# A change to a kernel

A Trainium2 kernel in Tile. Each change is traced through the code before it is run; then its result is given, and at the end why.

## The inputs

From the reference program:

~~~python
D_MODEL = 1024
BATCH = 1
SEQ = 1024
DEPTH = 1
GRID_W = 64
CTX_LEN = 256
N_HEADS = 8
HEAD_DIM = 64
ATTN_W = N_HEADS * HEAD_DIM
WIN_ROWS_MAX = 8
WIN_COLS = 16
FOURIER_GROUPS = 4
FOURIER_GROUP_DIM = 64
FOURIER_W = FOURIER_GROUPS * FOURIER_GROUP_DIM
CONV_W = 256
CONV_K = 31
N_BRANCHES = 3
NORM_EPS = 1e-6
IN_SIZES = (ATTN_W,) * 4 + (FOURIER_W,) * 2 + (CONV_W,) * 3 + (D_MODEL,) * N_BRANCHES
IN_W = sum(IN_SIZES)
kernel_name = 'hybrid_natten_fourier_conformer_prefix_block'
_drawn_inputs = setup_inputs
def setup_inputs(seed: int = 0) -> dict:
    key = jax.random.key(seed)
    ks = jax.random.split(key, 20)
    def nrm(k, shape, s):
        return jax.random.normal(k, shape, jnp.float32) * s
    return {
        'x': nrm(ks[0], (BATCH, SEQ, D_MODEL), 1.0),
        'c': nrm(ks[1], (BATCH, D_MODEL), 1.0),
        'ctx': nrm(ks[2], (BATCH, CTX_LEN, D_MODEL), 1.0),
        'c_ctx': nrm(ks[3], (D_MODEL,), 1.0),
        'w_mod': nrm(ks[4], (DEPTH, D_MODEL, 3 * D_MODEL), 0.5 * D_MODEL ** -0.5),
        'b_mod': nrm(ks[5], (DEPTH, 3 * D_MODEL), 0.01),
        'g_pre': 1.0 + nrm(ks[6], (DEPTH, D_MODEL), 0.02),
        'g_post': 1.0 + nrm(ks[7], (DEPTH, D_MODEL), 0.02),
        'w_in': nrm(ks[8], (DEPTH, D_MODEL, IN_W), D_MODEL ** -0.5),
        'rpb': nrm(ks[9], (DEPTH, N_HEADS, 2 * WIN_ROWS_MAX - 1, 2 * WIN_COLS - 1), 0.5),
        'w_four': nrm(ks[10], (DEPTH, FOURIER_W, FOURIER_W), FOURIER_W ** -0.5),
        'conv_dw': nrm(ks[11], (DEPTH, CONV_K, CONV_W), CONV_K ** -0.5),
        'conv_db': nrm(ks[12], (DEPTH, CONV_W), 0.01),
        'conv_ln_g': 1.0 + nrm(ks[13], (DEPTH, CONV_W), 0.02),
        'conv_ln_b': nrm(ks[14], (DEPTH, CONV_W), 0.01),
        'w_pw': nrm(ks[15], (DEPTH, CONV_W, CONV_W), CONV_W ** -0.5),
        'p_attn': nrm(ks[16], (DEPTH, ATTN_W, D_MODEL), ATTN_W ** -0.5),
        'p_four': nrm(ks[17], (DEPTH, FOURIER_W, D_MODEL), FOURIER_W ** -0.5),
        'p_conv': nrm(ks[18], (DEPTH, CONV_W, D_MODEL), CONV_W ** -0.5),
        'w_out': nrm(ks[19], (DEPTH, D_MODEL, D_MODEL), D_MODEL ** -0.5),
    }
def setup_inputs(seed=0):
    import zlib
    import numpy as np
    out = dict(_drawn_inputs(seed))
    spreads = {}
    factors = {'b_mod': 5.172,
     'g_pre': 6.523,
     'g_post': 25.982,
     'rpb': 5.323,
     'conv_db': 50.985,
     'conv_ln_g': 39.654,
     'conv_ln_b': 64.0}
    for name, (base, spread) in spreads.items():
        noise = np.random.default_rng([zlib.crc32(name.encode()), seed]).standard_normal(out[name].shape)
        drawn = base * np.exp(spread * noise) if base else spread * noise
        out[name] = jnp.asarray(drawn.astype(out[name].dtype))
    for name, factor in factors.items():
        out[name] = (out[name] * factor).astype(out[name].dtype)
    return out
~~~

## The kernel

This version passes the check below. Parts that the changes do not touch are left out, as marked.

~~~python
import math
from contextlib import ExitStack
import numpy as np
import concourse.bass as bass
import concourse.tile as tile
from concourse import mybir
from concourse._compat import with_exitstack
from concourse.masks import make_identity
F32 = mybir.dt.float32
F32R = mybir.dt.float32r
BF16 = mybir.dt.bfloat16
AF = mybir.ActivationFunctionType
ALU = mybir.AluOpType
PSUM = bass.MemoryType.PSUM
DRAM = bass.MemoryType.DRAM
P = 128
D = 1024
T = 1024
TC = 256
KT = D // P
EPS = 1e-6
NEG = -1.0e30
GW = 64
ROWS = T // GW
CONV_K = 31
PADL = CONV_K // 2
RPB_R0 = 5
RPB_ROWS = 26
RPB_PITCH = 32
# ... lines 30 to 32 left out
COL_BSH, COL_BSC, COL_GPRE, COL_C, COL_DB, COL_LG, COL_LB, COL_DW = 0, 8, 16, 24, 32, 34, 36, 38
NCOL = COL_DW + 2 * CONV_K
def dap(ap, offset, dims):
    return bass.AP(tensor=ap.tensor, offset=ap.offset + offset, ap=dims)
def f32(ap):
    return ap.bitcast(F32)
@with_exitstack
def block_kernel(ctx: ExitStack, tc: tile.TileContext, x, ctxt, cvec, cctx, wmodt, wgate,
                 rows2, cols, w_in, rpbp, w_four, w_pw, pst, w_out, masks, bdc, bds, dcos, dsin, out):
    nc = tc.nc
    pe, act, dve, pool, sp = nc.tensor, nc.scalar, nc.vector, nc.gpsimd, nc.sync
    def after(later, earlier):
        tc.add_manual_dep(later.ins, earlier.ins.name,
                          mybir.DependencyInfo(mybir.DependencyClass.NoSync, mybir.DependencyReason.DATA),
                          reason="issue order")
    def pools(stack, **kw):
        return stack.enter_context(tc.tile_pool(reuse_waits="tile", **kw))
    dpool = ctx.enter_context(tc.tile_pool(name="dpool", bufs=1, space=DRAM))
    vd = dpool.tile([T + TC, D], F32, name="vd")
    fcd = dpool.tile([8, P, T], F32, name="fcd")
    thd = dpool.tile([16, P, T], F32, name="thd")
    rsd = dpool.tile([1, T], F32, name="rsd")
    wsd = dpool.tile([8, P, 1024], F32, name="wsd")
    cst = ctx.enter_context(tc.tile_pool(name="cst", bufs=1))
    wp = ctx.enter_context(tc.tile_pool(name="wp", bufs=2))
    hstack = ctx.enter_context(ExitStack())
    hp = pools(hstack, name="hp", bufs=1)
    colt = cst.tile([P, NCOL], F32, name="colt")
    sp.dma_start(colt, cols)
    ident = cst.tile([P, P], F32, name="ident")
    make_identity(nc, ident)
    mhalf = cst.tile([P, 1], F32, name="mhalf")
    pool.memset(mhalf, -0.5)
    ones = cst.tile([P, P], F32, name="ones")
    pool.memset(ones, 1.0)
    hb = cst.tile([P, 4], F32, name="hb")
    dve.tensor_scalar(out=hb, in0=colt[:, COL_LG:COL_LG + 4], scalar1=0.5, scalar2=None, op0=ALU.mult)
    hh = [hp.tile([P, T], F32R, tag=f"hh{k}", name=f"hh{k}") for k in range(KT)]
    hl = [hp.tile([P, T], F32R, tag=f"hl{k}", name=f"hl{k}") for k in range(KT)]
    def split(src, hi, lo, lo_eng=None):
        return act.copy(hi, src), (lo_eng or pool).tensor_tensor(out=lo, in0=src, in1=f32(hi), op=ALU.subtract)
    wq = []
    held = []
    state = {"raw": 0, "spl": 0}
    def wreq(ap, k, n, parts=1, lo=None):
        wq.append([ap, k, n, None, None, None, parts, lo])
        return len(wq) - 1
    def emit_raw(i):
        while state["raw"] <= min(i, len(wq) - 1):
            e = wq[state["raw"]]
            t = wp.tile([P, e[1], e[2]], F32, tag="raw", bufs=2, name=f"raw{state['raw']}")
            sp.dma_start(t, e[0])
            e[3] = t
            state["raw"] += 1
    def emit_split(i):
        while state["spl"] <= min(i, len(wq) - 1):
# ... lines 89 to 94 left out
            e[4] = wp.tile([P, e[1], e[2]], F32R, tag="whi", name=f"whi{j}")
            e[5] = wp.tile([P, e[1], e[2]], F32R, tag="wlo", name=f"wlo{j}")
# ... lines 97 to 102 left out
    def wget(i):
        emit_split(i)
        emit_raw(i + 1)
        emit_split(i + 1)
        emit_raw(i + 2)
        return wq[i][4], wq[i][5]
    def wcol(c0, parts=1):
        return wreq(w_in[:, c0:c0 + P].rearrange("(k p) c -> p k c", p=P), KT, P, parts)
    def mm3(ps, wh, wl, mh, ml, start, stop, **kw):
        pe.matmul(ps, wh, mh, start=start, stop=False, **kw)
        pe.matmul(ps, wh, ml, start=False, stop=False, **kw)
        pe.matmul(ps, wl, mh, start=False, stop=stop, **kw)
    def tokens_half(pm, wh, wl, half):
        ps = pm.tile([P, 512], F32, tag="m", name="ps")
        s = slice(half * 512, half * 512 + 512)
        for k in range(KT):
            mm3(ps, wh[:, k], wl[:, k], hh[k][:, s], hl[k][:, s], k == 0, k == KT - 1)
            if k % 2 == 1 and k < KT - 1:
                yield None
        yield ps
    def run(gen):
        ps = None
        for v in gen:
            if v is not None:
                ps = v
        return ps
    def wv(ch, kk):
        return wreq(w_in[kk * 512:(kk + 1) * 512, V0 + ch * 256:V0 + ch * 256 + 256]
                    .rearrange("(k p) c -> p k c", p=P), 4, 256, 2)
    def wdft(m, ch):
        return wreq(m[:, ch * 256:(ch + 1) * 256].rearrange("(k p) c -> p k c", p=P), 4, 256, 2)
# ... lines 134 to 170 left out
    stm = ExitStack()
    p0 = pools(stm, name="p0", bufs=1)
    pz = pools(stm, name="pz", bufs=2)
    pst0 = pools(st, name="pst0", bufs=2, space=PSUM)
    ps0 = pools(st, name="ps0", bufs=1, space=PSUM)
# ... lines 176 to 179 left out
    H = (slice(0, 512), slice(512, 1024))
    def wide(tag, name):
        return wp.tile([P, KT, P], F32, tag=tag, name=name).rearrange("p k c -> p (k c)")
    def row_load(src, tag):
        r = wide("wlo", f"sr_{tag}")[0:1]
        sp.dma_start(r, src)
        return r, p0.tile([P, D], F32, name=f"sb_{tag}")
    def row_act(b, h, ps):
        act.activation(b[:, H[h]], ps, AF.Tanh, scale=0.5)
    def row_end(b, h, ps):
        dve.scalar_tensor_tensor(out=b[:, H[h]], in0=b[:, H[h]], scalar=1.0, in1=ps, op0=ALU.add, op1=ALU.mult)
    def row_half(r, b, h):
        ps = pst0.tile([P, 512], F32, tag="tp", name="ps")
        pe.matmul(ps, ones[0:1, :], r[:, H[h]], start=True, stop=True)
        row_act(b, h, ps)
        row_end(b, h, ps)
    wts = {}
    def load_mod(kt):
        wts[kt] = []
        for s in range(2):
            if kt < 5:
                t = pz.tile([P, D], F32, tag="wmod", name="wt", bufs=NB)
            else:
                t = p0.tile([P, D], F32, tag=f"x{2 * (kt - 5) + s}", name="wt")
            sp.dma_start(t, wmodt[s * D + kt * P:s * D + (kt + 1) * P, :])
            wts[kt].append(t)
    def modulation(kt, row, av, sv, which=(0, 1)):
        m = pz.tile([P, 1], F32, tag="mm", name="m")
        for s in which:
            jk = pz.tile([P, D], F32, tag="junk", name="jk", bufs=1)
            dve.tensor_tensor_reduce(out=jk, in0=wts[kt][s], in1=row, scale=0.5,
                                     scalar=colt[:, 8 * s + kt:8 * s + kt + 1],
                                     op0=ALU.mult, op1=ALU.add, accum_out=m if s else sv[:, kt:kt + 1])
        if 1 in which:
            dve.scalar_tensor_tensor(out=av[:, kt:kt + 1], in0=m, scalar=1.0,
                                     in1=colt[:, COL_GPRE + kt:COL_GPRE + kt + 1], op0=ALU.add, op1=ALU.mult)
    def norm_load(src, i, pl):
        xt = pl.tile([P, D], F32, tag=f"x{i}", name=f"x{i}")
        sp.dma_start(xt, src[i * P:(i + 1) * P, :])
        return xt
    def norm_scale(xt, pl, jp, jtag, eng=None):
        jk = jp.tile([P, D], F32, tag=jtag, name="sq", bufs=1)
        ms = pl.tile([P, 1], F32, tag="ms", name="ms", bufs=3)
        if eng is dve:
            dve.tensor_tensor_reduce(out=jk, in0=xt, in1=xt, scale=1.0 / D, scalar=EPS, op0=ALU.mult,
                                     op1=ALU.add, accum_out=ms)
        else:
            ss = pl.tile([P, 1], F32, tag="ss", name="ss", bufs=3)
            act.activation(jk, xt, AF.Square, accum_out=ss)
            dve.tensor_scalar(out=ms, in0=ss, scalar1=1.0 / D, scalar2=EPS, op0=ALU.mult, op1=ALU.add)
        rs = pl.tile([P, 1], F32, tag="rs", name="rs", bufs=3)
        pool.tensor_tensor(out=rs, in0=ms, in1=mhalf, op=ALU.pow)
        return lambda: dve.tensor_scalar(out=xt, in0=xt, scalar1=rs, scalar2=None, op0=ALU.mult)
    av = cst.tile([P, KT], F32, name="av")
    sv = cst.tile([P, KT], F32, name="sv")
    avc = cst.tile([P, KT], F32, name="avc")
    svc = cst.tile([P, KT], F32, name="svc")
    NB, XK = 11, (4, 5, 6)
    w0 = {}
    c_ps = [[ps0.tile([P, 512], F32, name=f"c{c}_{h}") for h in range(2)] for c in range(3)]
    def w0_load(k):
        w0[k] = [pz.tile([P, 384], F32, tag="w0r", name="wr", bufs=3)]
        sp.dma_start(w0[k][0], w_in[k * P:(k + 1) * P, CA0:CA0 + 384])
    def w0_split(k):
        w0[k] += [pz.tile([P, 384], F32R, tag=f"w0{x}", name=f"w0{x}", bufs=3) for x in "hl"]
        split(*w0[k])
    xT = {}
    def turn(k, h):
        tp = pst0.tile([P, 512], F32, tag="tp", name="tp")
        for i in range(4):
            pe.transpose(tp[:, i * P:(i + 1) * P], xts[h * 4 + i][:, k * P:(k + 1) * P], ident)
        if h == 0:
            if k < 6:
                xT[k] = wide(("raw", "whi", "wlo")[k // 2], f"xT{k}")
            elif k == 6:
                xT[k] = p0.tile([P, D], F32, tag="sq", name="xT6", bufs=1)
            else:
                xT[k] = pz.tile([P, D], F32, tag="wmod", name="xT7", bufs=NB)
        act.copy(xT[k][:, H[h]], tp)
    h32s = {}
    def h_mod(k, h, eng):
        t = h32s[k, h] = pz.tile([P, 512], F32, tag="h32", name="h32", bufs=3)
        src = xT[k][:, H[h]]
        if eng is act:
            act.activation(t, src, AF.Identity, scale=av[:, k:k + 1], bias=sv[:, k:k + 1])
        else:
            dve.tensor_scalar(out=t, in0=src, scalar1=av[:, k:k + 1], scalar2=sv[:, k:k + 1],
                              op0=ALU.mult, op1=ALU.add)
    def h_split(k, h, eng=None):
        split(h32s.pop((k, h)), hh[k][:, H[h]], hl[k][:, H[h]], eng)
    def h_part(k, h, eng=None, meng=act):
        h_mod(k, h, meng)
        h_split(k, h, eng)
    def c_part(k, h):
        _, wh, wl = w0[k]
        for lo in range(2):
            for c in range(3):
                cs = slice(c * P, (c + 1) * P)
                if lo:
                    pe.matmul(c_ps[c][h], wh[:, cs], hl[k][:, H[h]], start=False, stop=k == KT - 1)
                else:
                    pe.matmul(c_ps[c][h], wh[:, cs], hh[k][:, H[h]], start=k == 0, stop=False)
                    pe.matmul(c_ps[c][h], wl[:, cs], hh[k][:, H[h]], start=False, stop=False)
    crow, xrow = row_load(cvec, "c"), row_load(cctx, "x")
    xts = [norm_load(x, i, p0) for i in range(4)]
    load_mod(0)
    w0_load(0)
    xts += [norm_load(x, i, p0) for i in range(4, 8)]
    load_mod(1)
    w0_load(1)
    load_mod(2)
    w0_load(2)
    load_mod(3)
    def scales(i, eng=None):
        return norm_scale(xts[i], p0, p0 if eng is None else pz, "sq" if eng is None else "junk", eng)
    row_half(*crow, 0)
    sc = scales(0)
    row_half(*crow, 1)
    for h in range(2):
        pe.matmul(c_ps[1 + h][1], ones[0:1, :], xrow[0][:, H[h]], start=True, stop=True)
    sc()
    for i in (1, 2):
        scales(i)()
    sc = scales(3)
    modulation(0, crow[1], av, sv, (0,))
    sc()
    modulation(0, crow[1], av, sv, (1,))
    w0_split(0)
    w0_load(3)
    turn(0, 0)
    turn(1, 0)
    h_mod(0, 0, dve)
    sc4 = scales(4, dve)
    h_split(0, 0, dve)
    turn(2, 0)
    sc4()
    sc5 = scales(5)
    sc6 = scales(6, dve)
    turn(3, 0)
    c_part(0, 0)
    turn(4, 0)
    for h in range(2):
        row_act(xrow[1], h, c_ps[1 + h][1])
    sc5()
    sc7 = scales(7)
    turn(5, 0)
    sc6()
    sc7()
    for h in range(2):
        row_end(xrow[1], h, c_ps[1 + h][1])
    turn(6, 0)
    turn(7, 0)
    crow, xrow = crow[1], xrow[1]
    load_mod(4)
    load_mod(5)
    w0_load(4)
    load_mod(6)
    turn(0, 1)
    turn(1, 1)
    h_mod(0, 1, dve)
    modulation(1, crow, av, sv)
    h_split(0, 1)
    w0_split(1)
    turn(2, 1)
    turn(3, 1)
    h_part(1, 0, None, dve)
    c_part(0, 1)
    h_mod(1, 1, dve)
    turn(4, 1)
    h_split(1, 1)
    c_part(1, 0)
    modulation(2, crow, av, sv)
    w0_split(2)
    w0_load(5)
    turn(5, 1)
    h_part(2, 0, dve, dve)
    turn(6, 1)
    c_part(1, 1)
    h_part(2, 1, dve)
    turn(7, 1)
    load_mod(7)
    modulation(3, crow, av, sv)
    for k in range(2, KT):
        if k + 2 < KT:
            modulation(k + 2, crow, av, sv)
        if k + 1 < KT:
            w0_split(k + 1)
        if k + 4 < KT:
            w0_load(k + 4)
        if k == 4:
            emit_raw(1)
        if k == KT - 1:
            emit_split(0)
        for h in range(2):
            if k + 1 < KT:
                h_part(k + 1, h)
            c_part(k, h)
        if k in XK:
            modulation(XK.index(k), xrow, avc, svc)
    for k in range(len(XK), KT):
        modulation(k, xrow, avc, svc)
    sman.close()
    stm.close()
    sb = ExitStack()
# ... lines 384 to 387 left out
    u = [cv.tile([P, T + CONV_K - 1], F32, name=f"u{c}") for c in range(2)]
    cacc = [cva.tile([P, T], F32, name=f"cacc{c}") for c in range(2)]
# ... lines 390 to 392 left out
    def glu(c, h, ca, cb):
        th = gt.tile([P, 512], F32, tag="gth", name="th")
        act.activation(th, cb, AF.Tanh, scale=0.5)
        s = slice(PADL + h * 512, PADL + h * 512 + 512)
        dve.scalar_tensor_tensor(out=u[c][:, s], in0=th, scalar=1.0, in1=ca, op0=ALU.add, op1=ALU.mult)
    dwt = colt[:, COL_DW:COL_DW + 2 * CONV_K]
    dve.tensor_scalar(out=dwt, in0=dwt, scalar1=0.5, scalar2=None, op0=ALU.mult)
    def conv_gen(c):
        for k in range(CONV_K):
            w = dwt[:, c * CONV_K + k:c * CONV_K + k + 1]
            if k == 0:
                dve.tensor_scalar(out=cacc[c], in0=u[c][:, 0:T], scalar1=w,
                                  scalar2=colt[:, COL_DB + c:COL_DB + c + 1], op0=ALU.mult, op1=ALU.add)
            else:
                tc.keep_in_program_order(dve.scalar_tensor_tensor(
                    out=cacc[c], in0=u[c][:, k:k + T], scalar=w, in1=cacc[c], op0=ALU.mult, op1=ALU.add))
            yield
    for h in range(2):
        glu(0, h, c_ps[0][h], c_ps[2][h])
    ca1 = [cv.tile([P, 512], F32, name=f"ca1{h}") for h in range(2)]
    for h in range(2):
        act.copy(ca1[h], c_ps[1][h])
    st.close()
    def conv_all():
        for c in range(2):
            yield from conv_gen(c)
    conv = conv_all()
    def taps(n):
        for _ in range(n):
            next(conv, None)
# ... lines 423 to 426 left out
    kctx = [kcp.tile([P, 2, TC], F32R, name=f"kctx{p}") for p in range(4)]
    bx = ExitStack()
    hcp = pools(bx, name="hcp", bufs=1)
    ch_ = [hcp.tile([P, TC], F32R, name=f"ch{k}") for k in range(KT)]
    cl_ = [hcp.tile([P, TC], F32R, name=f"cl{k}") for k in range(KT)]
    yf = [hcp.tile([P, T], F32, name=f"yf{m}") for m in range(2)]
    fa = pools(bx, name="fa", bufs=1)
    uts = [fa.tile([P, T], F32, tag=f"fold{c}", name=f"ut{c}") for c in range(2)]
# ... lines 435 to 439 left out
    def defer(n, f):
        if now[0] is None:
            f()
        else:
            later.append((now[0] + n, f))
    def put_k(dst, ps, s):
        for h_, (a, b) in enumerate(((0, 64), (64, 0))):
            act.activation(dst[a:a + 64, h_, s], ps[a:a + 64], AF.Copy, scale=0.125)
            def low(h_=h_, a=a, b=b):
                dve.scalar_tensor_tensor(out=dst[b:b + 64, h_, s], in0=ps[a:a + 64], scalar=0.125,
                                         in1=f32(dst[a:a + 64, h_, s]), op0=ALU.mult, op1=ALU.subtract)
            defer(1, low)
    def gate_tile(wi, pmx, tmp, pre, post):
        wh, wl = wget(wi)
        for h in range(2):
# ... lines 455 to 457 left out
            th = tmp.tile([P, 512], F32, tag="gth", name="th")
            act.activation(th, ps, AF.Tanh, scale=0.5)
            s = slice(h * 512, h * 512 + 512)
            def gate(th=th, ps=ps, s=s):
                dve.scalar_tensor_tensor(out=th, in0=th, scalar=1.0, in1=ps, op0=ALU.add, op1=ALU.mult)
                pool.tensor_tensor(out=post(s), in0=pre(s), in1=th, op=ALU.mult)
            defer(1, gate)
            yield
    def col_tile(wi, use):
        wh, wl = wget(wi)
        for h in range(2):
            for v in tokens_half(pm, wh, wl, h):
                if v is not None:
                    use(h, v)
                yield
    def value_part(ch, wi, tiles):
        wh, wl = wget(i_v[ch][wi])
        for t in range(10):
            for kk in range(4):
# ... lines 477 to 481 left out
                mm3(tiles[t // 2][:, t % 2], lh, ll, wh[:, kk], wl[:, kk], k == 0 and t % 2 == 0,
                    k == KT - 1, skip_group_check=True)
            yield
            if wi == 1 and t % 2 == 1:
                for i in range(2):
                    vs = hb2["p"].tile([P, 2, 4, 64], F32R, tag="vs", name="vs")
# ... lines 488 to 492 left out
    def context_keys(p):
        wh, wl = wget(i_kc[p])
        ps = pm.tile([P, 256], F32, tag="m", name="ps")
        for k in range(KT):
            mm3(ps, wh[:, k], wl[:, k], ch_[k], cl_[k], k == 0, k == KT - 1)
            if k == 3:
                yield
        put_k(kctx[p], ps, slice(0, TC))
        yield
    def dft_part(ch, i, eo):
        wh, wl = wget(i_dft[ch][i])
        eo.append(pm.tile([P, 2, 256], F32, tag="m", name="eo"))
# ... lines 505 to 511 left out
        for m in range(2):
            pse, pso = eo[0][:, m], eo[1][:, m]
            es = b2.tile([P, 256], F32, tag="es", name="es")
# ... lines 515 to 523 left out
    def put_th(row):
        def use(h, v):
            th = gt.tile([P, 512], F32, tag="gth", name="th")
            act.activation(th, v, AF.Tanh, scale=0.5)
            sp.dma_start(thd[row][:, h * 512:h * 512 + 512], th)
        return use
    hb2 = {}
    def main_b():
# ... lines 532 to 534 left out
        for ch in range(2):
            tiles = [pm.tile([P, 2, 256], F32, tag="m", name="ps") for _ in range(5)]
# ... lines 537 to 549 left out
    def adv(n):
        for _ in range(n):
            next(main, None)
            tap["acc"] += tap["rate"]
            while tap["acc"] >= 1.0:
                tap["acc"] -= 1.0
                taps(1)
# ... lines 557 to 563 left out
    for k in range(KT):
        adv(1)
        tp = pt_.tile([P, 256], F32, tag="t", name="tp")
        for i in range(2):
            pe.transpose(tp[:, i * P:(i + 1) * P], cts[i][:, k * P:(k + 1) * P], ident)
        h32 = cz.tile([P, 256], F32, tag="h32", name="h32")
        act.activation(h32, tp, AF.Identity, scale=avc[:, k:k + 1], bias=svc[:, k:k + 1])
        split(h32, ch_[k], cl_[k])
    cxs.close()
# ... lines 573 to 577 left out
    def half_load(src, shape, tag, bp, b2, rtag=None):
        r = b2.tile(shape, F32, tag=rtag or f"cr{tag}", name=f"r_{tag}", bufs=2 if rtag else 1)
        sp.dma_start(r, src)
        hi = bp.tile(shape, F32R, name=f"h_{tag}")
        lo = bp.tile(shape, F32R, name=f"l_{tag}")
        split(r, hi, lo)
        return hi, lo
# ... lines 585 to 587 left out
    ef, of, alt = [], [], []
    def fold(c):
        ut = uts[c]
        e32 = b2.tile([P, 512], F32, tag="e32", name="e32", bufs=1)
        o32 = b2.tile([P, 512], F32, tag="o32", name="o32", bufs=1)
# ... lines 593 to 597 left out
        eh, el = bp.tile([P, 512], F32R, name=f"eh{c}"), bp.tile([P, 512], F32R, name=f"el{c}")
        oh, ol = bp.tile([P, 512], F32R, name=f"oh{c}"), bp.tile([P, 512], F32R, name=f"ol{c}")
# ... lines 600 to 603 left out
    def fold_alt(c):
        ut = uts[c]
        df = b2.tile([P, 512], F32, tag="e32", name="df", bufs=1)
        a32 = b2.tile([P, 2], F32, tag="a32", name="a32")
        pool.tensor_copy(a32[:, 0:1], ut[:, 512:513])
        dve.tensor_tensor(out=df, in0=ut[:, 0:T:2], in1=ut[:, 1:T:2], op=ALU.subtract)
        dve.tensor_reduce(out=a32[:, 1:2], in_=df, axis=mybir.AxisListType.X, op=ALU.add)
        ah, al = bp.tile([P, 2], F32R, name=f"ah{c}"), bp.tile([P, 2], F32R, name=f"al{c}")
        split(a32, ah, al)
        alt.append((ah, al))
# ... lines 614 to 618 left out
    for si, (bh_, bl_) in enumerate(((bch, bcl), (bsh, bsl))):
        for k in range(2):
            ps = pt_.tile([P, 256], F32, tag="t", name="ps")
            mm3(ps, bh_, bl_, wfh[:, k], wfl[:, k], True, True)
            hi = fa.tile([P, 256], F32R, name=f"wch{si}{k}")
            lo = fa.tile([P, 256], F32R, name=f"wcl{si}{k}")
# ... lines 625 to 628 left out
    for si, (f, nm) in enumerate(((ef, "a"), (of, "b"))):
        fh = fa.tile([P, 4, 256], F32R, tag="fold0" if si else "foldbh", name=f"{nm}h")
        fl = fa.tile([P, 4, 256], F32R, tag="fold1" if si else "foldbl", name=f"{nm}l")
        for n in range(4):
            ps = pt_.tile([P, 256], F32, tag="t", name="ps")
# ... lines 634 to 642 left out
    for m in range(2):
        ps = pt_.tile([P, 2], F32, tag="t", name="ps")
# ... lines 645 to 647 left out
        ed = bp.tile([P, 3], F32, name=f"ed{m}")
        act.copy(ed[:, 0:2], ps)
        act.activation(ed[:, 2:3], ps[:, 0:1], AF.Copy, scale=-1.0)
        edge.append(ed)
        adv(2)
# ... lines 653 to 669 left out
    WJ = (24, 32, 32, 24)
    CJ = (0, 8, 24, 40)
    MJ = (0, 1, 1, 2)
    mk = a1.tile([P, 6, 384], BF16, name="mk")
    pool.dma_start(mk, masks)
    raws = {}
    def bias_base(p, a, h_, ty):
        t = a1.tile([P, 12, 32], F32, tag=f"braw{h_}{ty}", name="braw")
        off = (2 * p + h_) * RPB_ROWS * RPB_PITCH + (RPB_R0 - 4 * a) * RPB_PITCH - 8 * ty
        sp.dma_start(t.rearrange("p a b -> p (a b)"),
                     dap(rpbp, off, [[RPB_PITCH, 8], [1, 16], [1, 384]]))
        raws[h_, ty] = t
    for h_ in range(2):
# ... lines 683 to 685 left out
    def k_tile(p):
        kst = a1.tile([P, 2, T], F32R, tag="kst", name="kst", bufs=2)
        wh, wl = wget(i_k[p])
        for h in range(2):
            for v in tokens_half(pm, wh, wl, h):
                if v is not None:
                    put_k(kst, v, slice(h * 512, h * 512 + 512))
                yield
        kv[p] = [kst, [], None]
    def q_tile(p):
        wh, wl = wget(i_q[p])
        for h in range(2):
            qd = a1.tile([P, 2, 2, 4, P], F32R, tag="qd", name="qd", bufs=3)
# ... lines 699 to 702 left out
                def put(h_, a, b, v=v, qd=qd):
                    src = v[a:a + 64].rearrange("p (r j c) -> p j r c", r=8, j=4)
                    def dst(q0, hl_):
                        return qd[q0:q0 + 64, hl_, h_, :, ::-1].rearrange("p j (r c) -> p j r c", r=8)
                    act.copy(dst(a, 0), src)
                    def low():
                        pool.tensor_copy(dst(b, 0), f32(dst(a, 0)))
                        dve.tensor_tensor(out=dst(a, 1), in0=src, in1=f32(dst(a, 0)), op=ALU.subtract)
                        dve.tensor_tensor(out=dst(b, 1), in0=src, in1=f32(dst(a, 0)), op=ALU.subtract)
                    defer(1, low)
# ... lines 713 to 716 left out
        vc = a1.tile([P, 2, 256], F32R, tag="vc", name="vc", bufs=2)
# ... lines 718 to 722 left out
    def main_l():
        yield from k_tile(0)
        yield from q_tile(0)
        yield from col_tile(i_s[3][1], put_th(11))
        yield from k_tile(1)
# ... lines 728 to 732 left out
    o32_ = bp.tile([P, P], F32, name="o32_")
    pool.memset(o32_, 1.0 / 256.0)
    omat = bp.tile([P, P], F32R, name="omat")
    act.copy(omat, o32_)
    yc = [bp.tile([P, T], F32, name=f"yc{m}") for m in range(2)]
    vs8 = bp.tile([P, 8], F32, name="vs8")
    halves = [slice(h * 512, h * 512 + 512) for h in range(2)]
    def split_ln(src):
        hi = b2.tile([P, 512], F32R, tag="lnh", name="hi", bufs=4)
        lo = b2.tile([P, 512], F32R, tag="lnl", name="lo", bufs=4)
        split(src, hi, lo)
        return hi, lo
    cs = [[split_ln(cacc[c][:, s]) for c in range(2)] for s in halves]
    sqs = [[], []]
    for h, s in enumerate(halves):
        adv(2)
        mean = pt_.tile([P, 512], F32, tag="sw", name="mean")
        for c in range(2):
            for i in range(2):
                pe.matmul(mean, omat, cs[h][c][i], start=(c + i == 0), stop=(c + i == 2))
        for c in range(2):
            dve.tensor_tensor(out=cacc[c][:, s], in0=cacc[c][:, s], in1=mean, op=ALU.subtract)
            t = b2.tile([P, 512], F32, tag="lnq", name="t")
            act.activation(t, cacc[c][:, s], AF.Square)
            sqs[h].append(split_ln(t))
    for h in range(2):
        adv(4)
        pv_ = psc.tile([P, 4, 2], F32, tag="sc", name="pv_")
        for t in range(4):
            ts_ = slice(t * P, (t + 1) * P)
            for c in range(2):
                for i in range(2):
                    pe.matmul(pv_[:, t], sqs[h][c][i][:, ts_], omat[:, 0:2], start=(c + i == 0), stop=(c + i == 2))
        dve.tensor_scalar(out=vs8[:, 4 * h:4 * h + 4], in0=pv_[:, :, 0], scalar1=EPS, scalar2=None, op0=ALU.add)
    rs8 = bp.tile([P, 8], F32, name="rs8")
    pool.tensor_tensor(out=rs8, in0=vs8, in1=mhalf[:, 0:1].to_broadcast([P, 8]), op=ALU.pow)
    sp.dma_start(rsd.rearrange("o (t p) -> p (o t)", p=P), rs8)
    rsb = bp.tile([P, T], F32, name="rsb")
    sp.dma_start(rsb, dap(rsd[0:1, 0:1], 0, [[0, P], [1, T]]))
    adv(7)
    zz = []
    for h, s in enumerate(halves):
        zz.append([])
        for c in range(2):
            z = cacc[c][:, s]
            dve.tensor_tensor(out=z, in0=z, in1=rsb[:, s], op=ALU.mult)
            th = b2.tile([P, 512], F32, tag="lnt", name="th")
            act.activation(th, z, AF.Tanh, scale=hb[:, c:c + 1], bias=hb[:, 2 + c:3 + c])
            dve.tensor_scalar(out=z, in0=z, scalar1=colt[:, COL_LG + c:COL_LG + c + 1],
                              scalar2=colt[:, COL_LB + c:COL_LB + c + 1], op0=ALU.mult, op1=ALU.add)
            dve.scalar_tensor_tensor(out=z, in0=th, scalar=1.0, in1=z, op0=ALU.add, op1=ALU.mult)
            zz[h].append(split_ln(z))
    for h, s in enumerate(halves):
        adv(4)
        for m in range(2):
            ms = slice(m * P, (m + 1) * P)
            ps = psw.tile([P, 512], F32, tag="sw", name="ps")
            for c in range(2):
                mm3(ps, pwh[:, c, ms], pwl[:, c, ms], *zz[h][c], c == 0, c == 1)
            act.activation(yc[m][:, s], ps, AF.Copy, scale=0.5)
            if h == 1:
                sp.dma_start(fcd[6 + m], yc[m])
# ... lines 795 to 800 left out
    attn = [aop.tile([P, T], F32, tag="attn", name="attn0", bufs=2)]
    a2 = pools(ats, name="a2", bufs=2)
    def s_tile(d):
        wh, wl = wget(i_s[d][2])
        for h in range(2):
            for v in tokens_half(pm, wh, wl, h):
                if v is not None:
                    th = a2.tile([P, 512], F32, tag="gth", name="th")
                    act.activation(th, v, AF.Tanh, scale=0.5)
                    sp.dma_start(thd[d][:, h * 512:h * 512 + 512], th)
                yield
    th3 = []
    def ga_tile(p):
        if p == 3:
            wh, wl = wget(i_ga[p])
            for h in range(2):
# ... lines 817 to 819 left out
                th = a2.tile([P, 512], F32, tag="th3", name="th3")
                act.activation(th, ps, AF.Tanh, scale=0.5)
                defer(1, lambda th=th, ps=ps: dve.scalar_tensor_tensor(
                    out=th, in0=th, scalar=1.0, in1=ps, op0=ALU.add, op1=ALU.mult))
# ... lines 824 to 828 left out
    FILL = {"k": k_tile, "q": q_tile, "s": s_tile, "g": ga_tile}
    live = {}
    def bias_add(p, a, j, h_):
        W = WJ[j]
        bias = a2.tile([P, 12, W], F32, tag="bias", name="bias")
        pool.tensor_tensor(out=bias, in0=raws[h_, min(j, 1)][:, :, 0:W],
                           in1=mk[:, a * 3 + MJ[j], 0:12 * W].rearrange("p (r w) -> p r w", w=W), op=ALU.add)
        live["bias", h_] = bias
        if j % 3 == 0 and (p, a) != (3, 1):
            bias_base(p + a, 1 - a, h_, j // 3)
    def scores(p, a, j, h_):
        kst, qds, vc = kv[p]
        W, C = WJ[j], CJ[j]
        n = 12 * W
        r0 = 4 * a
        if h_ == 0:
            vt = a2.tile([P, 3, 256], F32R, tag="vt", name="vt", bufs=2)
            for g in range(3):
                sp.dma_start(f32(vt[0:4 * W, g]),
                             dap(vd[0:1, 0:1], ((r0 + 4 * g) * GW + C) * D + p * 256,
                                 [[GW * D, 4], [D, W], [1, 256]]))
            live["vt", p, a, j] = vt
            live["sc"] = psc.tile([P, 2, 256], F32, tag="sc", name="pcs")
        pcs = live["sc"][:, h_]
        pw_ = psw.tile([P, n], F32, tag="sw", name="pw_")
        mov = kst[:, h_].rearrange("p (r c) -> p r c", c=GW)[:, r0:r0 + 12, C:C + W]
        qh = qds[a][:, 0, h_, j]
        ql = qds[a][:, 1, h_, j]
        pe.matmul(pcs, qh, kctx[p][:, h_], start=True, stop=False)
        pe.matmul(pcs, ql, kctx[p][:, h_], start=False, stop=True)
        pe.matmul(pw_, qh, mov, start=True, stop=False)
        pe.matmul(pw_, ql, mov, start=False, stop=True)
        live["ps", p, a, j, h_] = pcs, pw_
    def exps(p, a, j, h_):
# ... lines 863 to 865 left out
        mx = a2.tile([P, 2], F32, tag="mx", name="mx", bufs=3)
        dve.tensor_reduce(out=mx[:, 0:1], in_=pcs, axis=mybir.AxisListType.X, op=ALU.max)
        sb_ = a2.tile([P, n], F32, tag="sb", name="sb_")
        dve.tensor_tensor_reduce(out=sb_, in0=pw_, in1=bias.rearrange("p r w -> p (r w)"), scale=1.0,
                                 scalar=mx[:, 0:1], op0=ALU.add, op1=ALU.max, accum_out=mx[:, 1:2])
        nm = a2.tile([P, 1], F32, tag="nm", name="nm", bufs=3)
        dve.tensor_scalar(out=nm, in0=mx[:, 1:2], scalar1=-1.0, scalar2=None, op0=ALU.mult)
        pr = a2.tile([P, n + TC], F32, tag="pr", name="pr", bufs=3)
        sums = a2.tile([P, 2], F32, tag="sums", name="sums", bufs=3)
# ... lines 875 to 877 left out
    def norm(p, a, j, h_):
        pr, sums = live["pr", p, a, j, h_]
        rc = a2.tile([P, 1], F32, tag="rc", name="rc", bufs=3)
        dve.tensor_tensor(out=rc, in0=sums[:, 0:1], in1=sums[:, 1:2], op=ALU.add)
        dve.reciprocal(rc, rc)
        dve.tensor_scalar(out=pr, in0=pr, scalar1=rc, scalar2=None, op0=ALU.mult)
    def bands(j):
        return ((P, 0, 5),) if WJ[j] == 32 else ((4 * WJ[j], 0, 3), (P, 3, 5))
    def turn(p, a, j, h_):
        n, kw = 12 * WJ[j], 4 * WJ[j]
        pr, _ = live.pop(("pr", p, a, j, h_))
        tp = ppt.tile([P, 8, P], F32, tag="tp", name="tp")
        for b in range(5):
            src = pr[:, b * kw:(b + 1) * kw] if b < 3 else pr[:, n + (b - 3) * P:n + (b - 2) * P]
            pe.transpose(tp[0:(kw if b < 3 else P), b], src, ident)
        pt = a2.tile([P, 5, 2, P], F32R, tag="pt", name="pt")
        for q, b0, b1 in bands(j):
            act.copy(pt[0:q, b0:b1, 0], tp[0:q, b0:b1])
        live["pt", p, a, j, h_] = pt, tp
    def turn_lo(p, a, j, h_):
        pt, tp = live["pt", p, a, j, h_]
        for q, b0, b1 in bands(j):
            dve.tensor_tensor(out=pt[0:q, b0:b1, 1], in0=tp[0:q, b0:b1], in1=f32(pt[0:q, b0:b1, 0]),
                              op=ALU.subtract)
    def weighted(p, a, j, h_):
        vc = kv[p][2]
        kw = 4 * WJ[j]
        vt, (pt, _) = live["vt", p, a, j], live.pop(("pt", p, a, j, h_))
        if h_ == 0:
            live["pv"] = ppv.tile([P, 2, 2, P], F32, tag="pv", name="pv")
        o = live["pv"][:, h_].rearrange("p a b -> p (a b)")
        for b in range(5):
            vv = vt[0:kw, b, h_ * P:(h_ + 1) * P] if b < 3 else vc[:, b - 3, h_ * P:(h_ + 1) * P]
            mv = pt[0:(kw if b < 3 else P), b].rearrange("p a b -> p (a b)")
            pe.matmul(o, vv, mv, start=(b == 0), stop=(b == 4))
        live["o", p, a, j, h_] = o
    def swap(p, a, j, h_):
        if h_ == 0:
            live["t"] = (a2.tile([P, 256], F32, tag="pvs", name="s_"), a2.tile([P, 256], F32, tag="pvt", name="t_"))
        lo_, hi_ = ((64, 0), (0, 64))[h_]
        act.copy(live["t"][0][hi_:hi_ + 64], live["o", p, a, j, h_][lo_:lo_ + 64])
    def join(p, a, j, h_):
        s_, t_ = live["t"]
        o = live.pop(("o", p, a, j, h_))
        hi_ = (0, 64)[h_]
        dve.tensor_tensor(out=t_[hi_:hi_ + 64], in0=o[hi_:hi_ + 64], in1=s_[hi_:hi_ + 64], op=ALU.add)
        if h_ == 0:
            return
        dst = attn[p].rearrange("p (r c) -> p r c", c=GW)[:, 8 * a:8 * a + 8, 16 * j:16 * j + 16]
        pool.tensor_tensor(out=dst, in0=t_[:, 0:P][:, ::-1].rearrange("p (r c) -> p r c", c=16),
                           in1=t_[:, P:2 * P][:, ::-1].rearrange("p (r c) -> p r c", c=16), op=ALU.add)
# ... lines 929 to 931 left out
    def fill_pair(p):
        for what in plan[p]:
            yield from FILL[what[0]](int(what[1]))
    units = [(p, a, j, h_) for p in range(4) for a in range(2) for j in range(4) for h_ in range(2)]
    NU = len(units)
    cur, left = iter(()), 0
    bias_add(*units[0])
    for i in range(NU + 4):
        n = i % 16
        if n == 0:
            for _ in cur:
                pass
            if i < NU:
                cur, left = fill_pair(i // 16), 8 * len(plan[i // 16])
                if i > 0:
                    attn.append(aop.tile([P, T], F32, tag="attn", name=f"attn{i // 16}", bufs=2))
# ... lines 948 to 952 left out
        def at(lag, f):
            if 0 <= i - lag < NU:
                f(*units[i - lag])
# ... lines 956 to 981 left out
    mgt = [mp.tile([P, 4, T], F32, name=f"mg{i}") for i in range(2)]
# ... lines 983 to 988 left out
    def tmp(name):
        return d2.tile([P, 512], F32, tag="tmp", name=name)
    def slot(i, name):
        return gp.tile([P, T], F32R, tag=f"g{i}", name=name)
# ... lines 993 to 999 left out
    MG = (6, 5, 4, 7, 3, 2, 1, 0)
    ts = {}
    def parts(k):
        return [[f32(v) for v in bop[i][k]] for i in ((1, 1), 1, (2, 1), (2, 2))]
    def h_sums(k):
        (b11, l11), (b12, l12), _, (b22, l22) = parts(k)
        for n in (1, 2, 3, 0):
            i = 4 * k + (n - 1) % 4
            ts[n, k] = mg[MG[i // 2]][:, H[i % 2]]
        t0, t1, t2, t3 = (ts[n, k] for n in range(4))
        dve.tensor_tensor(out=t0, in0=b12, in1=l12, op=ALU.add)
        pool.tensor_tensor(out=t2, in0=b22, in1=l22, op=ALU.add)
        dve.tensor_tensor(out=t1, in0=t0, in1=b11, op=ALU.subtract)
        dve.tensor_tensor(out=t1, in0=t1, in1=l11, op=ALU.subtract)
        pool.tensor_tensor(out=t3, in0=t2, in1=t0, op=ALU.subtract)
        dve.tensor_tensor(out=t2, in0=t2, in1=t1, op=ALU.subtract)
    def h_last(k):
        b21, l21 = parts(k)[2]
        t2 = ts[4, k] = ts[2, k]
        pool.tensor_tensor(out=t2, in0=b21, in1=t2, op=ALU.subtract)
        pool.tensor_tensor(out=t2, in0=t2, in1=l21, op=ALU.add)
    def h_split(n, *ks):
        for k in ks:
            split(ts[n, k], *bop[n][k], pool if n == 4 else dve)
    ops = {}
    NP = len(pairs)
    def wtile(nm):
        return [wp.tile([P, KT, P], F32R, tag=t, name=nm) for t in ("whi", "wlo")]
    def put(n, name, src, hl_, j):
        dst = [v[:, 4 * j:4 * j + 4] for v in hl_]
        split(src, *dst, dve)
        ops[n, name] = dst
    def blocks(n):
        if n >= NP:
            c0, c1 = ((n - NP + 4 * i) * P for i in range(2))
            return (mgt[0][:, :, c0:c0 + P], mgt[1][:, :, c0:c0 + P],
                    mgt[0][:, :, c1:c1 + P], mgt[1][:, :, c1:c1 + P])
        r0, r1 = (wq[i][3] for i in pairs[n][2])
        return r0[:, 0:4], r0[:, 4:8], r1[:, 0:4], r1[:, 4:8]
    def prep_a(n):
        if n < NP:
            emit_raw(pairs[n][2][1])
        a11, a12, _, _ = blocks(n)
        c0 = wtile(f"c0{n}")
        put(n, "a11", a11, c0, 0)
        put(n, "a12", a12, c0, 1)
    def wsum(n, i):
        a11, a12, a21, a22 = blocks(n)
        i0, i1, op = ((a21, a22, ALU.add), (ops.get((n, 0)), a11, ALU.subtract), (a11, a21, ALU.subtract),
                      (a12, ops.get((n, 1)), ALU.subtract))[i]
        t = swp.tile([P, 512], F32, tag="sw", name=f"w{i}")
        t = t.rearrange("p (k c) -> p k c", k=4)
        (pool if n else dve).tensor_tensor(out=t, in0=i0, in1=i1, op=op)
        ops[n, i] = t
    def prep_b(n, which=(0, 1)):
        if 0 in which:
            ops[n, "c1"] = [slot(12 + i, f"c1{n}").rearrange("p (k c) -> p k c", k=8) for i in range(2)]
        for i in which:
            put(n, f"s{i + 1}", ops[n, i], ops[n, "c1"], i)
    def prep_c(n):
        c2 = wtile(f"c2{n}")
        put(n, "s3", ops[n, 2], c2, 0)
        put(n, "s4", ops[n, 3], c2, 1)
    def prep_d(n):
        c3 = (slot(14, f"c3{n}") if n < NP else hp.tile([P, T], F32R, tag="hh7", name=f"c3{n}"))
        c3 = c3.rearrange("p (k c) -> p k c", k=8)
        c3 = c3[:, 0:4], c3[:, 4:8]
        put(n, "a22", blocks(n)[3], c3, 0)
        if n < NP:
            emit_raw(pairs[n][2][1] + 2)
    def product(ps, n, a, b, start):
        ah, al = ops[n, a]
        for k in range(4):
            mm3(ps, ah[:, k], al[:, k], *(bop if n < NP else wop)[b][k], start and k == 0, k == 3, skip_group_check=True)
    def bank(name):
        return pm.tile([P, 512], F32, tag="m", name=name)
    def snap(n, ps, eng, name):
        t = tmp(name) if n < NP else d3.tile([P, 512], F32, name=name, **(dict(tag="tmp", bufs=2) if name == "s5" else dict(tag="c")))
        if eng is act:
            act.copy(t, ps)
        else:
            dve.tensor_copy(t, ps)
        return t
    def emit_th(row, h, src):
        th = d2.tile([P, 512], F32, tag="th", name="th", bufs=2)
        act.activation(th, src, AF.Tanh, scale=0.5)
        sp.dma_start(row[:, H[h]], th)
    def emit_gate(n, i, h, src):
# ... lines 1088 to 1092 left out
        if kind == "a":
            act.activation(mg[d + i][:, s], src, AF.Tanh, scale=0.5)
        elif kind == "s":
            emit_th(thd[d + i], h, src)
        else:
            th = d2.tile([P, 512], F32, tag="th", name="th", bufs=2)
            act.activation(th, src, AF.Tanh, scale=0.5)
            dve.scalar_tensor_tensor(out=th, in0=th, scalar=1.0, in1=src, op0=ALU.add, op1=ALU.mult)
            pool.tensor_tensor(out=mg[d + i][:, s], in0=mg[d + i][:, s], in1=th, op=ALU.mult)
            sp.dma_start(fcd[d + i][:, s], mg[d + i][:, s])
    def add(n, eng, a, b, name):
        t = tmp(name) if n < NP else a
        eng.tensor_tensor(out=t, in0=a, in1=b, op=ALU.add)
        return t
    px = {}
    pend = []
    def step(n, what):
        if what == "p1":
            px[n, "x"] = bank("x")
            product(px[n, "x"], n, "a11", (1, 1), True)
            px[n, "s1"] = snap(n, px[n, "x"], act, "s1")
        elif what == "p2":
            y = bank("y")
            product(y, n, "a12", (2, 1), True)
            emit_gate(n, 0, 0, add(n, dve, px[n, "s1"], y, "c11"))
        elif what == "p5":
            px[n, "z"] = bank("z")
            product(px[n, "z"], n, "s1", 1, True)
            px[n, "s5"] = snap(n, px[n, "z"], act, "s5")
        elif what == "p6":
# ... lines 1123 to 1139 left out
    def reg(i, h):
        emit_th(thd[12 + i], h, run(tokens_half(pm, *wf[i], h)))
# ... lines 1142 to 1174 left out
    def stack_load():
        for k in range(8):
            for t, s in zip((hh, hl), H):
                sp.dma_start(f32(t[k][:, H[0]]), fcd[k][:, s])
    def stack_in(*ks):
        for k in ks:
            gh.append(slot(order[2 * k], f"gh{k}"))
            gl.append(slot(order[2 * k + 1], f"gl{k}"))
        for t, s in zip((hh, hl), H):
            for k in ks:
                split(f32(t[k][:, H[0]]), gh[k][:, s], gl[k][:, s], dve)
    def go(n, *what):
        for w in what:
            step(n, w)
# ... lines 1189 to 1245 left out
    def hw(i, name):
        return hp.tile([P, T], F32, tag=hslot[i], name=name)
    wr = {}
    def load_blocks(j):
        for b in range(4):
            wr[b, j] = hw(2 * b + j, f"wr{b}{j}")
            r0 = (b // 2) * 512 + j * 256
            sp.dma_start(wr[b, j].rearrange("p (k c) -> p k c", k=2),
                         w_out[r0:r0 + 256, (b % 2) * 512:(b % 2) * 512 + 512].rearrange("(k p) c -> p k c", p=P))
    def wt(n, j, eng):
        i0, i1 = ((1, 0), (3, 4), (3, 1), (2, 5))[n]
        wr[4 + n, j] = wr[1, j] if n == 2 else hw((8, 10, None, 6)[n] + j, f"wt{n}{j}")
        eng.tensor_tensor(out=wr[4 + n, j], in0=wr[i0, j], in1=wr[i1, j], op=ALU.subtract)
    def wstore(n):
        for j in range(2):
            sp.dma_start(wsd[2 * n + j], wr[4 + n, j])
    WB = (0, 2, 4, 5, 6, 3, 7)
    WK = ((1, 1), (2, 1), 1, 2, 3, (2, 2), 4)
    WD = ((2, 3), (6, 7), (0, 1), (10, 11), (4, 5), (12, 13), (8, 9),
          (8, 9), (6, 7), (10, 11), (14, 15), (0, 1), (2, 3), (4, 5))
    WL = {8: 0, 9: 1, 10: 2, 11: 3, 12: 4}
    wop = {k: [None] * 4 for k in WK}
    wld = {}
    def wload(i):
        b, j = WB[i // 2], i % 2
        r0 = (b // 2) * 512 + j * 256
        t = wld[i] = (gp.tile([P, T], F32, tag=f"g{WL[i]}", name=f"wl{i}") if i in WL else
                      wp.tile([P, T], F32, tag="raw", name=f"wl{i}", bufs=2))
        sp.dma_start(t.rearrange("p (k c) -> p k c", k=2),
                     w_out[r0:r0 + 256, (b % 2) * 512:(b % 2) * 512 + 512].rearrange("(k p) c -> p k c", p=P)
                     if b < 4 else wsd[2 * (b - 4) + j].rearrange("p (k c) -> p k c", k=2))
    def wsplit(i, lo=None):
        b, j = WB[i // 2], i % 2
        v = [hp.tile([P, T], F32R, tag=hslot[t], name=f"wo{i}") if i < 7 else slot(t, f"wo{i}") for t in WD[i]]
        split(wld[i] if i in wld else wr[b, j], *v, lo or dve)
        for k in range(2):
            wop[WK[i // 2]][2 * j + k] = tuple(t[:, H[k]] for t in v)
    csil = cst.tile([P, KT], F32, name="csil")
    cth = cst.tile([P, KT], F32, name="cth")
# ... lines 1285 to 1287 left out
    def gw_load(k):
        if k < 8:
            t = gws[k] = hw((12, 13, 15)[k % 3], "gw")
            sp.dma_start(t, wgate[k * P:(k + 1) * P, :])
    def gate_rows(k):
        if k == 0:
            act.activation(cth, colt[:, COL_C:COL_C + KT], AF.Tanh, scale=0.5)
            dve.scalar_tensor_tensor(out=csil, in0=cth, scalar=1.0, in1=colt[:, COL_C:COL_C + KT],
                                     op0=ALU.add, op1=ALU.mult)
            dve.tensor_scalar(out=gacc, in0=gws[0], scalar1=csil[:, 0:1], scalar2=None, op0=ALU.mult)
        else:
            dve.scalar_tensor_tensor(out=gacc, in0=gws[k], scalar=csil[:, k:k + 1], in1=gacc,
                                     op0=ALU.mult, op1=ALU.add)
            if k > 0:
                gw_load(k + 2)
    def grow_load():
        for i in range(2):
            grow.append(hw(12 + i, "grow"))
            sp.dma_start(grow[i], dap(rows2, i * D, [[0, P], [1, D]]))
    def gate_end():
        ggb = gate["ggb"] = hw(15, "ggb")
        for s in H:
            ps = bank("ps")
            pe.matmul(ps, ones, gacc[:, s], start=True, stop=True)
            dve.scalar_tensor_tensor(out=ggb[:, s], in0=ps, scalar=0.5, in1=grow[0][:, s], op0=ALU.mult, op1=ALU.add)
            pool.tensor_tensor(out=ggb[:, s], in0=ggb[:, s], in1=grow[1][:, s], op=ALU.mult)
    thq = {}
    def th_load(d):
        for h in range(2):
            for b in (1, 2):
                t = thq[d, b, h] = tmp("th") if b == 1 else swp.tile([P, 512], F32, tag="sw", name="th")
                sp.dma_start(t, thd[d + 8 * (b == 1)][:, H[h]])
# ... lines 1320 to 1371 left out
    WS = {(4, 0): (0,), (4, 1): (1,), (5, 0): (2,), (5, 1): (3,), (6, 0): (4,), (6, 1): (5,), (7, 0): (6,)}
# ... lines 1373 to 1379 left out
    ssum = cst.tile([P, 16], F32, name="ssum")
    yrow, vrow = {}, {}
    def flush():
        while pend:
            emit_out(*pend.pop(0))
    xts = {}
    def x_load(n):
        for i in range(2):
            t = xts[n, i] = wp.tile([P, D], F32, tag="raw", name="xt", bufs=2)
            r = (n - NP + 4 * i) * P
            sp.dma_start(t, x[r:r + P, :])
    def emit_out(n, i, h, src):
# ... lines 1392 to 1395 left out
        sq = d3.tile([P, 512], F32, tag="tmp", name="sq", bufs=2)
        act.activation(sq, src, AF.Square, accum_out=ss)
        if first:
            v = vrow[t] = d3.tile([P, 1], F32, tag="v", name="v", bufs=4)
# ... lines 1400 to 1404 left out
        if (i, h) == (1, 0):
            y = yrow[t, h] = d3.tile([P, 512], F32, tag="c", name="y")
            dve.tensor_tensor(out=y, in0=src, in1=ggb[:, H[h]], op=ALU.mult)
        elif (n, i, h) == (NP + 3, 0, 1):
            y = yrow[t, h] = swp.tile([P, 512], F32, tag="sw", name="y")
# ... lines 1410 to 1417 left out
        rs = d3.tile([P, 1], F32, tag="rs", name="rs", bufs=2)
        pool.tensor_tensor(out=rs, in0=v, in1=mhalf, op=ALU.pow)
        xt = xts[n, i]
        def end(h, eng=dve):
            s = H[h]
            y = yrow[t, h]
            if eng is dve:
                dve.scalar_tensor_tensor(out=xt[:, s], in0=y, scalar=rs, in1=xt[:, s], op0=ALU.mult, op1=ALU.add)
            else:
                act.activation(y, y, AF.Identity, scale=rs)
                pool.tensor_tensor(out=xt[:, s], in0=xt[:, s], in1=y, op=ALU.add)
            sp.dma_start(out[t * P:(t + 1) * P, s], xt[:, s])
# ... lines 1430 to 1512 left out
def _masks():
    m = np.full((P, 6, 384), NEG, np.float32)
    for a in range(2):
        for jt, (j, W, C) in enumerate(((0, 24, 0), (1, 32, 8), (3, 24, 40))):
            v = m[:, a * 3 + jt, :12 * W].reshape(8, 16, 12, W)
            for r in range(8):
                rs = min(max(8 * a + r - 4, 0), ROWS - 8) - 4 * a
                for c in range(16):
                    cs = min(max(16 * j + c - 8, 0), GW - 16) - C
                    v[7 - r, 15 - c, rs:rs + 8, cs:cs + 16] = 0.0
    return m
def _constants():
    n = np.arange(512)
    ph = 2.0 * np.pi * ((n[:, None] * n[None, :]) % 1024) / 1024.0
    d = np.arange(64)
    pd = 2.0 * np.pi * ((d[:, None] * d[None, :]) % 64) / 64.0
    bc, bs = np.zeros((P, P)), np.zeros((P, P))
    for i in range(2):
        s = slice(64 * i, 64 * i + 64)
        bc[s, s], bs[s, s] = np.cos(pd) / 256.0, np.sin(pd) / 256.0
    return [a.astype(np.float32) for a in (bc, bs, np.cos(ph), np.sin(ph))]
def kernel(**inputs):
# ... lines 1535 to 1537 left out
    def col(v, n):
        return v.reshape(n, P).T
# ... lines 1540 to 1557 left out
    for name, a in arrays.items():
        a = np.ascontiguousarray(a)
        feed[f"in_{name}_dram"] = a
        aps.append(nc.dram_tensor(f"in_{name}_dram", a.shape, mybir.dt.from_np(a.dtype), kind="ExternalInput").ap())
    o = nc.dram_tensor("out_0_dram", (T, D), F32, kind="ExternalOutput").ap()
# ... lines 1563 to 1567 left out
~~~

## The check

Each version is built for the chip and then run in the instruction-level simulator with its race detector on. The run must end, and the outputs must be finite and agree with the reference within bounds. A version can fail by a data race, a semaphore race, a deadlock, NaN or inf, wrong values, a read of memory that it has not written, or a refusal by the build. The simulator fills memory that was never written with NaN and refuses most reads of bytes that still belong to an earlier tile. Tile gives a tile its slot at its first write; tiles of one tag take their slots in the order in which the code first writes them, while other ready work may be reordered; a deadlock over slots is found when the kernel is built. The race detector takes semaphore waits and drains, with what follows from them, as order. Queue order serves between TensorE's matmuls and transposes, except in the row-tile case below; on another engine it does not order a compute instruction's write after an earlier compute instruction's read, whatever the distance. It also counts as data races, when nothing orders them, two engines on one PSUM bank and 32-partition quadrant, reads included; two matmuls from different row tiles of one tiling mode into one bank and quadrant; and two Pool instructions in which different Q7 cores both read or both write the same 16 partitions, the cores being counted from each operand's start partition. A wait on an engine's compute instruction covers its earlier compute instructions. Most reads of SBUF or PSUM bytes last written under another tensor's name are refused, padding included.

## Change 1, to the kernel above

~~~diff
--- before.py
+++ after.py
@@ -280,7 +280,7 @@
                 else:
                     pe.matmul(c_ps[c][h], wh[:, cs], hh[k][:, H[h]], start=k == 0, stop=False)
                     pe.matmul(c_ps[c][h], wl[:, cs], hh[k][:, H[h]], start=False, stop=False)
-    crow, xrow = row_load(cvec, "c"), row_load(cctx, "x")
+    crow = row_load(cvec, "c")
     xts = [norm_load(x, i, p0) for i in range(4)]
     load_mod(0)
     w0_load(0)
@@ -295,8 +295,6 @@
     row_half(*crow, 0)
     sc = scales(0)
     row_half(*crow, 1)
-    for h in range(2):
-        pe.matmul(c_ps[1 + h][1], ones[0:1, :], xrow[0][:, H[h]], start=True, stop=True)
     sc()
     for i in (1, 2):
         scales(i)()
@@ -318,18 +316,15 @@
     turn(3, 0)
     c_part(0, 0)
     turn(4, 0)
-    for h in range(2):
-        row_act(xrow[1], h, c_ps[1 + h][1])
     sc5()
     sc7 = scales(7)
     turn(5, 0)
     sc6()
     sc7()
-    for h in range(2):
-        row_end(xrow[1], h, c_ps[1 + h][1])
     turn(6, 0)
     turn(7, 0)
-    crow, xrow = crow[1], xrow[1]
+    crow = crow[1]
+    xrow = p0.tile([P, D], F32, name="sb_x")
     load_mod(4)
     load_mod(5)
     w0_load(4)
@@ -358,8 +353,14 @@
     h_part(2, 1, dve)
     turn(7, 1)
     load_mod(7)
+    xraw = p0.tile([P, D], F32, tag="x6", name="xraw")
+    sp.dma_start(xraw, dap(cctx, 0, [[0, P], [1, D]]))
     modulation(3, crow, av, sv)
     for k in range(2, KT):
+        if k == 3:
+            act.activation(xrow, xraw, AF.Tanh, scale=0.5)
+        if k == 4:
+            dve.scalar_tensor_tensor(out=xrow, in0=xrow, scalar=1.0, in1=xraw, op0=ALU.add, op1=ALU.mult)
         if k + 2 < KT:
             modulation(k + 2, crow, av, sv)
         if k + 1 < KT:
~~~

### Trace

1. Hunks in order.
 - Load line: `row_load(cctx, "x")` goes. With it go one `wp` tile of tag "wlo" (`sr_x`), one SP DMA, and the early `p0.tile` named `sb_x`.
 - Two matmuls `ones[0:1, :] x xrow[0]` into banks `c_ps[1][1]` and `c_ps[2][1]` go.
 - The two `row_act` and two `row_end` calls on those banks go. `crow = crow[1]` stays, and `xrow` becomes a fresh `p0` tile [128, 1024] F32 with the old name `sb_x`.
 - After `load_mod(7)`: new tile `xraw`, `p0` tag "x6", filled by an SP DMA from `dap(cctx, 0, [[0, P], [1, D]])`.
 - In the k loop: ACT Tanh of `xraw` into `xrow` at k=3; DVE `(xrow + 1) * xraw` into `xrow` at k=4.

2. Value of `xrow`. Before: the ones matmul put the row r on every partition, `row_act` made tanh(0.5 r), and `row_end` made (tanh + 1) * r. Now the DMA with partition step 0 and count 128 puts r[0..1023] on every partition. ACT makes tanh(0.5 r), and DVE makes (that + 1) * r. It is the same formula, with `scale=0.5` again taken up by `scale=0.5` in `modulation`. No half is missed, as both instructions cover all 1024 columns.

3. Shape and bounds of the source. Does `cctx` hold 1024 contiguous floats? The removed `sp.dma_start(r, src)` filled a [1, 1024] tile from it, and each array passes through `np.ascontiguousarray`. `dap` adds to `ap.offset`, so it reads elements 0..1023, in bounds. The array setup in `kernel` is partly left out, but the old destination fixes the size. `grow_load` builds a descriptor of the same form. The Trainium skill's DMA page allows a source to repeat as a broadcast, and requires only the destination to name each element once; here it names 128 x 1024 distinct ones. The destination's dim 0 is the 128 partitions.

4. Who holds tag "x6", which has `bufs=1`? The first is `norm_load(x, 6, p0)`. `load_mod(kt)` for kt >= 5 uses x{2*(kt-5)+s}: kt=5 takes x0 and x1, kt=6 takes x2 and x3, kt=7 takes x4 and x5. None takes x6. `xT[6]` uses "sq" and `xT[7]` uses "wmod". Thus the printed sequence on x6 is xts[6], then xraw.

5. Is `xts[6]` dead when `xraw` is first written? Its readers are `scales(6, dve)`, the in-place `sc6()`, and `turn(k, h)` with h=1 (tiles 4..7), for k=0..7. The last is `turn(7, 1)`, which is written before `load_mod(7)` and before the new DMA. No later line of this stage reads xts[6]; `xts = {}` belongs to the output stage. The slot release waits on the PE transposes and the DVE accesses. Tag x4 has the same set of accessors (load DMA, DVE, PE) and is refilled one line earlier by `load_mod(7)`. A write over unread bytes is closed by Tile's release of xts[6], which depends on all its accessors.

6. Can the SP queue lock up? The `xraw` DMA stands behind the two DMAs of `load_mod(7)`, which wait for `turn(7, 1)` as well, since that turn also reads tiles 4 and 5. What does `turn(7, 1)` need? It needs a "tp" slot (2, freed by `act.copy`), and `xT[7]`, already placed by `turn(7, 0)`. Tag "wmod" holds 10 tiles from kt=0..4 plus xT7 = 11 = NB. No DMA issued after xraw is needed for it. The next SP work is `w0_load(6)` at k=2, which waits for w0[3]'s release after `c_part(3, ...)` in trip k=3. Is xraw ahead of it, so that ACT at k=3 is not waiting for something behind w0_load(6)? Yes: the xraw line precedes the loop. Even if DMAs are reordered, xraw does not depend on c_part(3). No cycle.

7. ACT at trip k=3. `act.activation(xrow, xraw)` waits for the xraw DMA only. `sb_x` has one tile, so it has no earlier owner. ACT's following instructions, the `h_part(4, h)` modulation and high copies, are delayed at most by that DMA, which depends on older PE work.

8. First trips and reads of `xrow`. k=2: no touch. k=3: Tanh writes it. k=4: the DVE line stands at the top of the trip; then, at the bottom, `k in XK` is true and `modulation(0, xrow, avc, svc)` reads the finished row. k=5 and k=6 run modulations 1 and 2; then `range(3, 8)` runs 3..7. All eight come after the k=4 write and before `stm.close()`. `wts[0..7]` still stand: wmod is not reused and x0..x5 hold kt=5..7. Does DVE reading its own result need a wait? The Trainium skill says the DRAIN does not make a same-engine read-after-write safe. Here `xrow` and `xraw` are Tile tiles accessed by ordinary instructions, so the semaphore for each true dependency is generated: ACT to DVE, DVE to DVE and DMA to both.

9. Operand rules for the DVE line. `in0=xrow` and `in1=xraw` are both SBUF, fp32, start partition 0, with an immediate scalar. The output over `in0` is elementwise at equal addresses. The start quadrants agree, so the hang condition for two SBUF inputs is not met. The Tanh is SBUF to SBUF with an immediate scale.

10. PSUM after the removals. Banks `c_ps[1][1]` and `c_ps[2][1]` lose two early writers and their ACT and DVE readers. Who now writes them first? `c_part(0, 1)`: its high-by-high matmul has `start=k == 0`, hence True, and it clears the bits and overwrites. No accumulation relied on the removed matmuls. The waits that left were PE on ACT and DVE reads of these banks; with the reads gone, nothing remains for them to guard. `c_part(0, 0)` uses the h=0 banks, untouched.

11. Tag "wlo", two slots. Formerly sr_c, sr_x, xT4, xT5; now sr_c, xT4, xT5, then the first `wlo` weight tile. xT4 takes the free slot, and xT5 needs sr_c released after `row_half(*crow, 1)`, long before. At k=7 `emit_split(0)` needs a slot whose reader `h_part(4, ...)` ran in trip 3. Its body is partly left out, but the tag order is plain. Could a partial read of sr_c's bytes be met through xT4 or xT5? Each half is written whole by `act.copy(xT[k][:, H[h]], tp)` before `h_mod(k, h)` reads it.

12. Names and space. `row_half(*crow, h)` still sees the pair (r, b) before `crow = crow[1]`. The old `xrow[1]` has no use left. `sb_x` keeps its 4 KiB per partition, and `xraw` shares x6 at the same [P, D] F32 size, so `p0` does not grow.

13. Weighing. No fault was met. The riskiest new access is the DMA into slot x6 while transposes may still read the normalised x tile. The placement after `turn(7, 1)`, with the tile release, closes it. Next is the order of the `xrow` writes at k=3 and k=4 against the first modulation at the end of k=4, which also holds. The expectation is a pass, with small residual doubt over left-out lines.

Verdict before the run: it passes the check (chance of passing: 92 in 100).

### Result

The version passed the check.

## Why change 1 passed

A near version deadlocked:

~~~text
DeadlockException: Deadlock detected!
Tile wt_320 (needed by I-321, InstDMACopy from kernel.py::204) is waiting for a slot of tag 'wmod' of pool 'pz' (bufs=11); all of that tag's slots are held by wt_135, wt_137, wt_149, wt_151, wt_155, wt_157, wt_161, wt_163, wt_318, xT7_313, xraw_315.
If the tiles on a line above must be live at the same time, raise bufs= for their tag or give some of them another tag.
  line 1563, in kernel: with tile.TileContext(nc) as tc:
~~~

From that version to this one:

~~~diff
--- before.py
+++ after.py
@@ -325,6 +325,4 @@
     turn(7, 0)
     crow = crow[1]
-    xraw = pz.tile([P, D], F32, tag="wmod", name="xraw", bufs=NB)
-    sp.dma_start(xraw, dap(cctx, 0, [[0, P], [1, D]]))
     xrow = p0.tile([P, D], F32, name="sb_x")
     load_mod(4)
@@ -356,7 +354,10 @@
     turn(7, 1)
     load_mod(7)
+    xraw = p0.tile([P, D], F32, tag="x6", name="xraw")
+    sp.dma_start(xraw, dap(cctx, 0, [[0, P], [1, D]]))
     modulation(3, crow, av, sv)
-    act.activation(xrow, xraw, AF.Tanh, scale=0.5)
     for k in range(2, KT):
+        if k == 3:
+            act.activation(xrow, xraw, AF.Tanh, scale=0.5)
         if k == 4:
             dve.scalar_tensor_tensor(out=xrow, in0=xrow, scalar=1.0, in1=xraw, op0=ALU.add, op1=ALU.mult)
~~~

The easiest break is where the broadcast row lives. Tag "wmod" has `NB` = 11 slots. `load_mod(0)` to `load_mod(4)` first-write 10 tiles and `xT[7]` is the eleventh. The kt=0 weights cannot leave early: `modulation(0, xrow, avc, svc)` reads them at the end of trip k=4.

The near version put `xraw` in "wmod" as well, making 12. Its message lists the holders: eight `wt` tiles of kt=0..3, `wt_318`, `xT7_313` and `xraw_315`. `wt_320`, the second tile of `load_mod(4)`, has no slot, yet `modulation(4, ...)` needs it at k=2, written before the k=4 line that last reads `xraw`. That the scheduler could not run the `xraw` readers first is likely from that order; the message does not show it.

The passing version uses `p0.tile([P, D], F32, tag="x6", name="xraw")`. No `load_mod` takes x6, and its only earlier owner, `xts[6]`, is last read by `turn(7, 1)`, written just above. The deciding rule, that a tag's tiles wait for one of its `bufs` slots, comes from the message; the counts come from the code. The values hold because `(tanh(0.5 r) + 1) * r` is complete before the first `xrow` modulation, and `start=k == 0` opens the bank on its own.

On a chip. No chip run of this version is shown, and a pass in the simulator leaves that open.

The trace in hindsight. The forecast was right. Steps 4, 5 and 6 decided it: x6 is otherwise unclaimed, its old owner is dead, and "wmod" is exactly full at 11.

Step 6 has one false clause: `w0_load(6)` "waits for w0[3]'s release after `c_part(3, ...)`". The DMA fills tag "w0r", whose slot of w0[3] is read only by `split(*w0[k])` in `w0_split(3)`, written in trip k=2 just before `w0_load(6)`. `c_part` reads only the hi and lo tiles. The conclusion that no cycle arises stands.

Step 3 rested partly on the left-out array setup in `kernel`, and step 11 on the partly left-out `emit_split`. The pass settles both doubts for the simulator.

To carry over. When a staging tile is added or moved to a shared tag, count every tile of that tag still live against `bufs`, at its first write and at each later first write of that tag while it is live, including ones with a late second reader, and check that the chosen tag's previous owner has its last read written earlier.
